# A change to a kernel

A Trainium2 kernel in raw Bass. Each change is traced through the code before it is run; then its result is given, and at the end why.

## The inputs

From the reference program:

~~~python
D_MODEL = 1024
BATCH = 1
SEQ = 1024
DEPTH = 1
D_MIX = D_MODEL
HY_WIDTH = D_MIX // 4
LRU_WIDTH = D_MIX // 4
MLA_HEADS = 8
MLA_V_DIM = (D_MIX - HY_WIDTH - LRU_WIDTH) // MLA_HEADS
MLA_NOPE_DIM = MLA_V_DIM
MLA_ROPE_DIM = MLA_V_DIM // 2
MLA_KV_LORA = 4 * MLA_V_DIM
MLA_Q_LORA = 12 * MLA_V_DIM
ROPE_THETA = 10000.0
Q_BLOCK = 128
HY_ORDER = 2
HY_SHORT_CONV = 3
HY_POS_EMB = 33
HY_FILTER_FFN = 64
HY_FAST_DECAY = 0.3
HY_SLOW_DECAY = 1.5
HY_DECAY_TARGET = 1e-2
LRU_BLOCKS = 4
LRU_BLOCK_WIDTH = LRU_WIDTH // LRU_BLOCKS
LRU_CONV = 4
LRU_C = 8.0
N_EXPERTS = 16
EC_CAPACITY_FACTOR = 2
EXPERT_FF = D_MODEL
EPS = 1e-5
IN_SIZES = [(HY_ORDER + 1) * HY_WIDTH, LRU_WIDTH, LRU_WIDTH, MLA_Q_LORA, MLA_KV_LORA, MLA_ROPE_DIM]
N_IN = sum(IN_SIZES)
IN_SPLITS = [int(v) for v in np.cumsum(IN_SIZES)[:-1]]
kernel_name = "hybrid_hyena_rglru_mla_ecmoe_encoder"
F32 = jnp.float32
~~~

The reference program's inputs, by name, type and shape:

~~~text
x: float32 [1, 1024, 1024]
ln_in_g: float32 [1024]
ln_in_b: float32 [1024]
w_in: float32 [1, 1024, 2336]
hy_conv_w: float32 [1, 3, 768]
hy_conv_b: float32 [1, 768]
hy_ffn_w1: float32 [1, 33, 64]
hy_ffn_b1: float32 [1, 64]
hy_sin_f1: float32 [1, 64]
hy_ffn_w2: float32 [1, 64, 64]
hy_ffn_b2: float32 [1, 64]
hy_sin_f2: float32 [1, 64]
hy_ffn_w3: float32 [1, 64, 1024]
hy_skip: float32 [1, 2, 256]
lru_conv_w: float32 [1, 4, 256]
lru_conv_b: float32 [1, 256]
lru_wa: float32 [1, 2, 4, 64, 64]
lru_ba: float32 [1, 2, 256]
lru_wx: float32 [1, 2, 4, 64, 64]
lru_bx: float32 [1, 2, 256]
lru_lambda: float32 [1, 2, 256]
mla_q_norm_g: float32 [1, 768]
mla_w_uq: float32 [1, 768, 768]
mla_kv_norm_g: float32 [1, 256]
mla_w_ukv: float32 [1, 256, 1024]
group_norm_g: float32 [1, 1024]
w_out: float32 [1, 1024, 1024]
ln_mix_g: float32 [1, 1024]
ln_mix_b: float32 [1, 1024]
router_w: float32 [1, 1024, 16]
exp_w_gate: float32 [1, 16, 1024, 1024]
exp_w_up: float32 [1, 16, 1024, 1024]
exp_w_down: float32 [1, 16, 1024, 1024]
ln_ffn_g: float32 [1, 1024]
ln_ffn_b: float32 [1, 1024]
~~~

## The kernel

This version passes the check below. Parts that the changes do not touch are left out, as marked.

~~~python
import numpy as np
import concourse.bass as bass
from concourse import mybir
from contextlib import ExitStack
F32 = mybir.dt.float32
F32R = mybir.dt.float32r
U32 = mybir.dt.uint32
ALU = mybir.AluOpType
ACT = mybir.ActivationFunctionType
AX = mybir.AxisListType
P = 128
D = 1024
T = 1024
KT = D // P
TT = T // P
HALF = 512
HYW = D // 4
LRW = D // 4
NH, DV, DR = 8, 64, 32
DQ = DV + DR
QL, KVL = 12 * DV, 4 * DV
FFN, POS = 64, 33
NE, CAP = 16, 2 * T // 16
NE2 = 32 + NE
NIN = 3 * HYW + 2 * LRW + QL + KVL + DR
EPS = 1e-5
ALPHA = 2.0 ** 0.25
SCALE = float(DQ) ** -0.5
LRU_C = 8.0
MAGIC = 1.5 * 2.0 ** 23
TWO_PI_HI = 6.28125
TWO_PI_LO = 2.0 * np.pi - 6.28125
PI_IN = 3.1415925
C_HYW, C_HYB, C_LRW, C_LRB = 0, 18, 24, 32
C_BA, C_BX, C_LAM, C_QG, C_KVG = 34, 38, 42, 46, 52
C_GN, C_LG, C_LB, N_PAR = 54, 62, 70, 78
def shape_constants():
# ... lines 38 to 40 left out
    rot = np.eye(P)[partner]
# ... lines 42 to 52 left out
    w = np.pi * (2 * j + 1) / (2.0 * T)
    fall = np.concatenate([w, np.pi - w])
    n = order[:, None]
    tau = (np.arange(HALF) + 0.5)[:, None]
    inv = 1.0 / T
    rope = 10000.0 ** (-np.arange(0, DR, 2, dtype=f32) / f32(DR))
    rang = (np.arange(T, dtype=f32)[:, None] * rope.astype(f32)[None, :]).astype(np.float64).T
    out = {
        "c_tab": tab, "c_pos": z[order].T, "c_win": window[order],
        "c_fc": np.cos(n * w), "c_fs": np.sin(n * w),
        "c_dc": np.cos(tau * fall), "c_ds": np.sin(tau * fall),
        "c_ic": (np.cos(tau * fall) * inv).T, "c_is": (np.sin(tau * fall) * inv).T,
        "c_rot": rot,
        "c_cos": np.concatenate([np.cos(rang), np.cos(rang)] * (P // DR)),
        "c_sin": np.concatenate([-np.sin(rang), np.sin(rang)] * (P // DR)),
    }
    return {k: np.ascontiguousarray(v, dtype=f32) for k, v in out.items()}
def encoder(nc, A, out):
    ctx = ExitStack()
    with ctx:
        def sem(name):
            return ctx.enter_context(nc.semaphore(name))
        WORDS, ARENA_AT = 53200, 16512
        arena = nc.alloc_sbuf_tensor_at("arena", [P, WORDS], F32, offset=ARENA_AT)
        psum = ctx.enter_context(nc.psum_tensor("psum", [P, 8 * HALF], F32))
        def mem(at, *dims, p0=0, p1=P):
            n = int(np.prod(dims))
            assert at + n <= WORDS
            return shaped(arena[p0:p1, at:at + n], dims)
        def shaped(v, dims):
            if len(dims) == 2:
                v = v.rearrange("p (a b) -> p a b", a=dims[0])
            elif len(dims) == 3:
                v = v.rearrange("p (a b c) -> p a b c", a=dims[0], b=dims[1])
            elif len(dims) == 4:
                v = v.rearrange("p (a b c d) -> p a b c d", a=dims[0], b=dims[1], c=dims[2])
            return v
        def parts(at, *dims, p1=P):
            n = int(np.prod(dims))
            both = nc.alloc_sbuf_tensor_at(f"split_at_{at}_{dims[-1]}", [P, 2 * n], F32R, offset=ARENA_AT + 4 * at)
            return shaped(both[0:p1, 0:n], dims), shaped(both[0:p1, n:2 * n], dims), shaped(both[0:p1, 0:n].bitcast(F32), dims)
        def bank(b, n=1, p0=0, p1=P):
            return psum[p0:p1, HALF * b:HALF * (b + n)]
        def dram(name, shape):
            return nc.dram_tensor(name, shape, F32, kind="Internal").ap()
# ... lines 98 to 100 left out
        ident, ones = mem(0, 128), mem(128, 128)
# ... lines 102 to 109 left out
        mv = mem(624, 2, 2)
# ... lines 111 to 119 left out
        idxf_t, gate_t = mem(728, NE), mem(744, NE)
        idx_t = mem(760, NE).bitcast(U32)
        idx_e = mem(704, 4).bitcast(U32)
        gate_e = mem(778, 2)
# ... lines 124 to 163 left out
        rot = mem(784, 128)
# ... lines 165 to 177 left out
        xres, x1t = mem(46032, 2, D), mem(48080, 2, D)
        x1T = [mem(27600, D), mem(52176, D)]
        rw = mem(24528, KT, NE)
        accb = mem(50128, 2, D)
        affT = mem(9168, T // 2, p1=NE2)
        WC, WS = 12, 4
        wraw = mem(28624, WC, 4 * HALF)
        wsplit = [parts(12240 + 4096 * i, 4, HALF) for i in range(WS)]
        xe, xeT, hidT = mem(976, 2, D), parts(3024, KT, CAP), parts(7120, KT, CAP)
        sil, hid, ye = mem(5072, 2, HALF), mem(6096, D), mem(9168, 2, D)
        best, idxs = mem(10192, 4, CAP, p1=NE2), mem(10704, CAP, p1=NE2).bitcast(U32)
        pick = mem(10832, 3, NE)
        gff, bff = mem(28624, D), mem(29648, D)
        fin = mem(16336, TT, D)
        fin_rstd = mem(696, TT)
        s_tab, s_par, s_wint, s_fmat = sem("tables_ld"), sem("params_ld"), sem("window_ld"), sem("filter_mats_ld")
        s_x = [sem(f"x_ld{i}") for i in range(3)]
        s_eps, s_parT, s_parc = sem("eps_set"), sem("params_turned"), sem("params_copied")
        s_fmm, s_arg, s_sin, s_f3 = sem("ffn_psum"), sem("sine_arg"), sem("sine_done"), sem("filter_psum")
        s_hw, s_hab = sem("filter_windowed"), sem("filter_folded")
        s_st, s_sd, s_xn, s_xst, s_xp, s_xT = sem("in_stats"), sem("in_root"), sem("in_normed"), sem("xhat_stored"), sem("x_turned"), sem("xT_done")
        s_dft, s_fodd, s_kf = sem("filter_sums_psum"), sem("filter_odd_copied"), sem("spectra_done")
        s_w = [sem(f"w_in_ld{i}") for i in range(3)]
        s_pj, s_pja, s_pjv = sem("proj_psum"), sem("proj_read_act"), sem("proj_read_dve")
        s_ut, s_uta, s_utv = sem("hyena_turned"), sem("hyena_copied_act"), sem("hyena_copied_dve")
        s_dmat = sem("dft_ld")
# ... lines 204 to 218 left out
        s_gb, s_rw, s_gff = sem("gains_ld"), sem("router_w_ld"), sem("ffn_gains_ld")
        s_xh = [sem(f"xhat_ld{i}") for i in range(2)]
        s_res, s_mix, s_mixu, s_mst, s_msd, s_x1 = sem("residual"), sem("mix_psum"), sem("mix_read"), sem("mix_stats"), sem("mix_root"), sem("x1_done")
        s_x1st, s_acst, s_acc = [sem(f"x1_stored{i}") for i in range(2)], [sem(f"acc_stored{i}") for i in range(2)], sem("acc_scaled")
        s_x1p, s_x1ta, s_x1tv, s_lg = sem("x1_turned"), sem("x1T_act"), sem("x1T_dve"), sem("logits")
        s_rm, s_re, s_aff, s_afT = sem("router_max"), sem("router_exp"), sem("affinity"), sem("affinity_turned")
        s_topk, s_idxp, s_idxc = sem("topk_done"), sem("idx_turned"), sem("idx_ready")
        s_wc, s_wcu = [sem(f"expert_w_ld{c}") for c in range(WC)], sem("expert_w_used")
        s_ie, s_xe = sem("expert_idx"), [sem(f"xe_gathered{i}") for i in range(2)]
        s_xep, s_xea, s_xev = sem("xe_turned"), sem("xeT_act"), sem("xeT_dve")
        s_whi, s_wlo = sem("expert_w_high"), sem("expert_w_split")
        s_sil, s_hid = sem("silu_done"), sem("hidden_done")
        s_ht, s_hta, s_htv = sem("hid_turned"), sem("hidT_act"), sem("hidT_dve")
        s_yea, s_yev, s_sc = sem("ye_act"), sem("ye_dve"), sem("scattered")
        s_fx, s_out = s_wc[0:TT], sem("out_stored")
        s_fst, s_fsd, s_fg, s_fi, s_fn, s_fo = sem("final_stats"), sem("final_root"), sem("final_gained"), sem("final_inverse"), sem("final_normed"), sem("final_done")
        s_dve, s_act, s_pool = sem("dve_chain"), sem("act_chain"), sem("pool_chain")
        def links(eng, chain):
            count = [0]
            def link(ins):
                count[0] += 1
                ins.then_inc(chain, 1)
                eng.wait_ge(chain, count[0])
            return link
        def tokens(ap):
            return ap.rearrange("(t p) d -> p t d", p=P)
        def rows(ap):
            return ap.rearrange("(k p) n -> p k n", p=P)
        def flat(ap3):
            return ap3.rearrange("p a b -> p (a b)")
        def reverse(m, a, b):
            return u_hy[:, m, T - 1 - a:T - 1 - b:-1]
# ... lines 251 to 254 left out
        PROJ = ([(P * m, P) for m in range(10)] + [(KV0 + P * m, P) for m in range(2)] + [(KR0, DR)]
                + [(CQ0 + P * m, P) for m in range(6)])
        N_HY, I_LR, I_LG, I_KV, I_KR, I_CQ = 6, 6, 8, 10, 12, 13
        CHUNKS = [(256 * c, 256) for c in range(5)] + [(KV0, 256), (KR0, DR)] + [(CQ0 + 256 * c, 256) for c in range(3)]
        LAST = [1, 3, 5, 7, 9, 11, 12, 14, 16, 18]
        def chunk_of(i):
            return min(c for c in range(len(CHUNKS)) if LAST[c] >= i)
        def proj_bank(i):
            return 2 * (i % 2) if i < N_HY else 6 if i < I_LG else 4 + 2 * (i % 2)
        def proj_before(i):
            return max([j for j in range(i) if proj_bank(j) == proj_bank(i)], default=None)
        def dve_reads(i):
            return sum(j not in (I_LG, I_LG + 1, I_KR) for j in range(i + 1))
        def act_read(i):
            if i in (I_KV, I_KV + 1):
                return s_sq, i - I_KV + 1
            return (s_sq, i - I_CQ + 3) if i >= I_CQ else (s_pja, min(i, I_KV) + 1)
        HEADS = [("key", i) for i in range(4)] + [("rope", 0), ("query", 0), ("rope", 1), ("query", 1), ("query", 2), ("query", 3)]
        U_HEAD0 = HEADS.index(("query", 0))
        N_UNIT = NH * TT
        WOUT_AT = [TT * h + qt for h in range(3, 7) for qt in (5, 7)]
        GROUPS_AT = [N_UNIT - 7, N_UNIT - 5, N_UNIT - 3, N_UNIT - 2]
        def heads_bank(u):
            return 4 + 2 * (u % 2)
        def dve_heads(u):
            return sum(kind != "rope" for kind, _ in HEADS[:u + 1])
        block = ctx.enter_context(nc.Block())
        @block.sync
        def _(sp):
# ... lines 284 to 316 left out
            def load_w(c):
                c0, w = CHUNKS[c]
                if c >= 3:
                    sp.wait_ge(s_pj, LAST[c - 3] + 1)
                sp.dma_start(win_w[:, c % 3, :, 0:w], w_in[:, :, c0:c0 + w]).then_inc(s_w[c % 3], 16)
# ... lines 322 to 332 left out
            for dst, name, n_k, d0 in ((wq, "mla_w_uq", 6, 0), (wqr, "mla_w_uq", 6, DV), (wk, "mla_w_ukv", 2, 0), (wv, "mla_w_ukv", 2, DV)):
                w = dst.shape[2] // NH
                for k in range(n_k):
                    src = A[name][0, P * k:P * k + P, :].rearrange("p (h n) -> p h n", h=NH)[:, :, d0:d0 + w]
                    sp.dma_start(dst[:, k, :].rearrange("p (h n) -> p h n", h=NH), src).then_inc(s_mw, 16)
            sp.wait_ge(s_z, 8)
            for dst, name in ((rot, "c_rot"), (cos_t, "c_cos"), (sin_t, "c_sin")):
                sp.dma_start(dst, A[name]).then_inc(s_rope, 16)
            load_w(5)
            sp.wait_ge(s_zero, 1)
# ... lines 343 to 356 left out
            for dst, src in ((gin, A["ln_in_g"]), (bin_, A["ln_in_b"]), (gmix, A["ln_mix_g"][0]), (bmix, A["ln_mix_b"][0])):
                sp.dma_start(dst, src.partition_broadcast(P)).then_inc(s_gb, 16)
            for i in range(2):
                sp.dma_start(xres[:, i, :], xh_tok[:, i, :]).then_inc(s_xh[i], 16)
            sp.wait_ge(s_oT, TT)
            sp.dma_start(rw, rows(A["router_w"][0])).then_inc(s_rw, 16)
            def load_chunk(e, c):
                if c < 8:
                    half, kind, k = c // 4, ("exp_w_gate", "exp_w_up")[c % 4 // 2], c % 2
                else:
                    half, kind, k = c % 2, "exp_w_down", (c - 8) // 2
                w = A[kind][0]
                w = w[e] if isinstance(e, int) else w[bass.ds(e, 1)].rearrange("a k n -> (a k) n")
                src = w[HALF * k:HALF * k + HALF, HALF * half:HALF * half + HALF]
                sp.dma_start(wraw[:, c].rearrange("p (k n) -> p k n", k=4), rows(src)).then_inc(s_wc[c], 16)
# ... lines 372 to 378 left out
            sp.wait_ge(s_mix, TT)
            for c in range(1, 8):
                load_chunk(0, c)
            sp.wait_ge(s_lg, TT)
            for i in range(2):
                sp.wait_ge(s_acst[i], 16 * TT // 2)
            for c in range(8, WC):
                load_chunk(0, c)
            with sp.Fori(1, NE) as e:
                for c in range(WC):
                    sp.wait_ge(s_wlo, WC * e + (c + 1 - WC))
                    load_chunk(e, c)
            sp.wait_ge(s_wlo, WC * (NE - 1) + 1)
            for dst, name in ((gff, "ln_ffn_g"), (bff, "ln_ffn_b")):
                sp.dma_start(dst, A[name][0].partition_broadcast(P)).then_inc(s_gff, 16)
            sp.wait_ge(s_sc, 16 * NE)
            for i in range(TT):
                sp.dma_start(fin[:, i, :], acc_tok[:, i, :]).then_inc(s_fx[i], 16)
            for i in range(TT):
                sp.wait_ge(s_fo, i + 1)
                sp.dma_start(out_tok[:, i, :], fin[:, i, :]).then_inc(s_out, 16)
            sp.wait_ge(s_out, 16 * TT)
        @block.gpsimd
        def _(pool):
            link = links(pool, s_pool)
            pool.memset(eps, EPS).then_inc(s_eps, 1)
            for nt in range(8):
                pool.wait_ge(s_hw, nt + 1)
                fwd, bwd = hw[:, nt % 2, 0:HALF], hw[:, nt % 2, HALF:]
                if nt == 0:
                    link(pool.memset(bwd[0:1, :], 0.0))
                pool.tensor_tensor(hf[:, nt, 0, :], fwd, bwd, ALU.add)
                pool.tensor_tensor(hf[:, nt, 1, :], fwd, bwd, ALU.subtract).then_inc(s_hab, 1)
            pool.wait_ge(s_z, 8)
            pool.memset(lruw, 0.0).then_inc(s_zero, 1)
            pool.memset(kr, 0.0).then_inc(s_zero, 1)
            pool.wait_ge(s_gb, 64)
            for i in range(TT):
                res = xres[:, i % 2, :]
                pool.wait_ge(s_xh[i % 2], 16 * (i // 2 + 1))
                link(pool.tensor_tensor(res, res, gin, ALU.mult))
                pool.tensor_tensor(res, res, bin_, ALU.add).then_inc(s_res, 1)
            def gather(e, n):
                copied, col = 2 * e + 2, slice(e, e + 1) if isinstance(e, int) else bass.ds(e, 1)
                pool.tensor_copy(idx_e[:, n:n + 1], idx_t[:, col]).then_inc(s_ie, 1)
                pool.tensor_copy(gate_e[:, n % 2:n % 2 + 1], gate_t[:, col]).then_inc(s_ie, 1)
                pool.wait_ge(s_ie, copied)
                if not isinstance(e, int):
                    pool.tensor_tensor(idle[:, 0:1], eps, eps, ALU.add)
                pool.indirect_dma_start(xe[:, n % 2, :], None, x1_dram,
                                        bass.IndirectOffsetOnAxis(ap=idx_e[:, n:n + 1], axis=0)).then_inc(s_xe[n % 2], 16)
            def finish(e, n, more):
                pool.wait_ge(s_yea, e + 1)
                pool.wait_ge(s_yev, e + 1)
                if more:
                    gather(e + 2, (n + 2) % 4)
                if not (isinstance(e, int) and e == 0):
                    pool.wait_ge(s_sc, 16 * e)
                if not isinstance(e, int):
                    pool.tensor_tensor(idle[:, 1:2], eps, eps, ALU.add)
                pool.indirect_dma_start(acc_dram, bass.IndirectOffsetOnAxis(ap=idx_e[:, n:n + 1], axis=0),
                                        ye[:, n % 2, :], None, compute_op=ALU.add).then_inc(s_sc, 16)
            for c in range(WS):
                _, lo, hi = wsplit[c]
                pool.wait_ge(s_whi, c + 1)
                pool.tensor_tensor(flat(lo), wraw[:, c], flat(hi), ALU.subtract).then_inc(s_wlo, 1)
            for i in range(2):
                pool.wait_ge(s_x1st[i], 16 * TT // 2)
                pool.wait_ge(s_acst[i], 16 * TT // 2)
            pool.wait_ge(s_idxc, 1)
            gather(0, 0)
            gather(1, 1)
            finish(0, 0, True)
            finish(1, 1, True)
            with pool.Fori(0, (NE - 4) // 4) as group:
                for i in range(2, 6):
                    finish(4 * group + i, i % 4, True)
            finish(NE - 2, (NE - 2) % 4, False)
            finish(NE - 1, (NE - 1) % 4, False)
            pool.wait_ge(s_gff, 32)
            for i in range(TT):
                pool.wait_ge(s_fn, i + 1)
                pool.tensor_tensor(fin[:, i, :], fin[:, i, :], bff, ALU.add).then_inc(s_fo, 1)
        @block.scalar
        def _(act):
            link = links(act, s_act)
            a = act.activation
            def sines(layer):
                for j in range(2):
                    act.wait_ge(s_arg, 2 * layer + j + 1)
                    h = slice(HALF * j, HALF * j + HALF)
                    a((h1, h2)[layer][:, h], warg[:, h], ACT.Sin).then_inc(s_sin, 1)
            def in_root(i):
                act.wait_ge(s_st, i + 1)
                a(sd[:, i % 2:i % 2 + 1], mv[:, i % 2, 1:2], ACT.Sqrt, bias=eps).then_inc(s_sd, 1)
            def x_copy(i):
                act.wait_ge(s_xp, i + 1)
                src = bank(4 + 2 * (i % 2), 2)
                for k in range(KT):
                    ins = a(xT[:, k, P * i:P * i + P], src[:, P * k:P * k + P], ACT.Identity,
                            scale=par[:, C_LG + k:C_LG + k + 1], bias=par[:, C_LB + k:C_LB + k + 1])
                ins.then_inc(s_xT, 1)
# ... lines 481 to 496 left out
            for jt in range(4):
                act.wait_ge(s_dft, jt + 1)
                if jt:
                    act.wait_ge(s_kf, 4 * jt)
                a(fodd[:, 0, :], bank(4 * (jt % 2) + 1), ACT.Copy).then_inc(s_fodd, 1)
                a(fodd[:, 1, :], bank(4 * (jt % 2) + 3), ACT.Copy).then_inc(s_fodd, 1)
            def hy_copy(m):
                act.wait_ge(s_ut, 2 * m + 1)
                a(g_hy[:, m // 2, :, 0, P * (m % 2):P * (m % 2) + P],
                  bank(4).rearrange("p (i c) -> p i c", i=4), ACT.Copy).then_inc(s_uta, 1)
            act.wait_ge(s_xst, 16 * TT)
            for m in range(N_HY):
# ... lines 509 to 516 left out
            def odd_copies(o):
                for i in range(4):
                    act.wait_ge(s_inv, 4 * o + i + 1)
                    if i or o:
                        act.wait_ge(s_z, 4 * o + i)
                    a(odd, bank(i)[:, HYW:], ACT.Copy).then_inc(s_od, 1)
            def lr_centre(c):
                act.wait_ge(s_pj, I_LR + c + 1)
                a(xr[:, c, :], bank(6, 2), ACT.Identity, scale=par[:, C_LRW + 4 + c:C_LRW + 5 + c],
                  bias=par[:, C_LRB + c:C_LRB + c + 1]).then_inc(s_pja, 1)
# ... lines 527 to 559 left out
            def squares(i, n):
                act.wait_ge(s_pj, i + 1)
                if n:
                    act.wait_ge(s_ssq, n)
                a(sq, bank(proj_bank(i), 2), ACT.Square).then_inc(s_sq, 1)
            def rms_root(dst, n, k):
                act.wait_ge(s_ssq, n)
                a(dst, bank(2, 2), ACT.Sqrt, scale=1.0 / k, bias=eps).then_inc(s_rsd, 1)
# ... lines 568 to 591 left out
            def heads_copy(u):
                act.wait_ge(s_hp, u + 1)
                kind, i = HEADS[u]
                if kind == "rope":
                    if i:
                        act.wait_ge(s_qro, 1)
                    dst, src = qrope, bank(heads_bank(u), 2)
                else:
                    at = (k_at if kind == "key" else q_at)[i // 2]
                    dst, src = at[0:DV, 2 * i % 4, :], bank(heads_bank(u), 2, 0, DV)
                a(dst, src, ACT.Copy).then_inc(s_hpa, 1)
            def head_high(h, part):
                if h >= 2:
                    act.wait_ge(s_qk, TT * (h - 1))
                if part == 0:
                    a(qs[h % 2][0][0:DQ, :], q_at[h // 4][:, h % 4, :], ACT.Copy).then_inc(s_qkh, 1)
                else:
                    a(ks[h % 2][0][0:DV, :], k_at[h // 4][:, h % 4, :], ACT.Copy).then_inc(s_qkh, 1)
            def rotary_high(slot):
                a(ks[slot][0][DV:DQ, :], kr[DV:DQ, :], ACT.Copy).then_inc(s_qkh, 1)
            def probs_copy(n):
                act.wait_ge(s_tr, 2 * n + 1)
                if n >= 2:
                    act.wait_ge(s_pv, n - 1)
                a(pT[:, n % 2, 0:HALF], bank(4), ACT.Copy).then_inc(s_pta, 1)
# ... lines 617 to 629 left out
            for n in range(NH * TT):
# ... lines 631 to 646 left out
                if n in GROUPS_AT:
                    g, c = divmod(GROUPS_AT.index(n), 2)
                    act.wait_ge(s_qkl, 2 * NH + 2)
                    act.wait_ge(s_rb, 3)
                    a((y_hy, y_lru)[g][0][:, c, :], (yT_hy, hs)[g][:, c, :], ACT.Copy).then_inc(s_yh, 1)
            probs_copy(NH * TT - 1)
            def y_copy(t):
                act.wait_ge(s_oT, t + 1)
                o4 = bank(6 + t % 2).rearrange("p (c t) -> p c t", c=4)
                a(y_at[0][0][:, :, P * t:P * t + P], o4[:, 0:2, :], ACT.Copy)
                a(y_at[1][0][:, :, P * t:P * t + P], o4[:, 2:4, :], ACT.Copy).then_inc(s_yh, 1)
            for t in range(TT + 1):
                if t < TT:
                    act.wait_ge(s_ov, NH * TT - TT + t + 1)
                    link(a(o_sq, o_at[:, t, :], ACT.Square, accum_out=ass[:, t:t + 1]))
                    a(asd[:, t:t + 1], ass[:, t:t + 1], ACT.Sqrt, scale=1.0 / (NH * DV), bias=eps).then_inc(s_osd, 1)
                if t:
                    y_copy(t - 1)
            def router_exp(i):
                act.wait_ge(s_rm, i + 1)
                a(aff[:, i % 4, 32 * (i // 4):32 * (i // 4) + NE], bank(6)[:, NE * (i % 2):NE * (i % 2) + NE], ACT.Exp, bias=rmx[:, i % 2:i % 2 + 1],
                  accum_out=rsm[:, i % 2:i % 2 + 1]).then_inc(s_re, 1)
            for i in range(TT + 2):
                if i < TT:
                    act.wait_ge(s_mst, i + 1)
                    a(sd[:, i % 2:i % 2 + 1], mv[:, i % 2, 1:2], ACT.Sqrt, bias=eps).then_inc(s_msd, 1)
                    act.wait_ge(s_x1, i + 1)
                    if i >= 2:
                        act.wait_ge(s_acst[i % 2], 16 * (i // 2))
                    else:
                        act.wait_ge(s_yl, 2)
                    a(accb[:, i % 2, :], x1t[:, i % 2, :], ACT.Copy, scale=ALPHA).then_inc(s_acc, 1)
                    act.wait_ge(s_acc, i + 1)
                    act.dma_start(acc_tok[:, i, :], accb[:, i % 2, :]).then_inc(s_acst[i % 2], 16)
                if 1 <= i <= TT:
                    act.wait_ge(s_x1p, 2 * i - 1)
                    if i >= 3:
                        act.wait_ge(s_lg, i - 2)
                    a(x1T[(i - 1) % 2][:, 0:HALF], bank(4), ACT.Copy).then_inc(s_x1ta, 1)
                if i >= 2:
                    router_exp(i - 2)
            def high(e, c):
                act.wait_ge(s_wc[c], 16 * e + 16)
                if not (isinstance(e, int) and WC * e + c < WS):
                    act.wait_ge(s_wcu, WC * e + (c + 1 - WS))
                a(flat(wsplit[c % WS][0]), wraw[:, c], ACT.Copy).then_inc(s_whi, 1)
            def turned(dst, b, bank_, event, n, done):
                act.wait_ge(event, n)
                a(flat(dst[0])[:, HALF * b:HALF * b + HALF], bank(bank_), ACT.Copy).then_inc(done, 1)
            def expert(e, slot, first, last):
                for c in range(WC):
                    ahead = c + WS - 1
                    if (ahead < WC or not last) and not (first and slot == 0 and ahead < WS):
                        high(e + ahead // WC, ahead % WC)
                    if c in (1, 5):
                        act.wait_ge(s_wcu, WC * e + (c + 1))
                        a(sil[:, c // 4, :], bank(c // 2), ACT.Silu).then_inc(s_sil, 1)
                    if c in (5, 8):
                        turned(hidT, c // 8, 4, s_ht, 2 * e + c // 8 + 1, s_hta)
                    if c in (7, 9) and not last:
                        turned(xeT, c // 9, 5, s_xep, 2 * e + 2 + c // 9 + 1, s_xea)
                    if c == 10:
                        act.wait_ge(s_wcu, WC * e + 11)
                        if not first:
                            act.wait_ge(s_sc, 16 * e - 16)
                        a(ye[:, slot, 0:HALF], bank(6), ACT.Copy, scale=gate_e[:, slot:slot + 1]).then_inc(s_yea, 1)
            for i in range(2):
                act.wait_ge(s_x1st[i], 16 * TT // 2)
            act.wait_ge(s_lg, TT)
            act.wait_ge(s_mixu, TT)
            act.wait_ge(s_x1, TT)
            for c in range(WS):
                high(0, c)
            act.wait_ge(s_idxc, 1)
# ... lines 721 to 729 left out
            for i in range(TT):
                act.wait_ge(s_fst, i + 1)
                a(sd[:, i % 2:i % 2 + 1], mv[:, i % 2, 1:2], ACT.Sqrt, bias=eps).then_inc(s_fsd, 1)
                act.wait_ge(s_fi, i + 1)
                act.wait_ge(s_fg, i + 1)
                a(fin[:, i, :], fin[:, i, :], ACT.Copy, scale=fin_rstd[:, i:i + 1]).then_inc(s_fn, 1)
        @block.tensor
        def _(pe):
            mm = pe.matmul
            def x_turn(i):
                pe.wait_ge(s_xn, i + 1)
                if i >= 2:
                    pe.wait_ge(s_xT, i - 1)
                for k in range(KT):
                    ins = pe.transpose(bank(4 + 2 * (i % 2), 2)[:, P * k:P * k + P], xr_in[:, i % 3, P * k:P * k + P], ident)
                ins.then_inc(s_xp, 1)
# ... lines 746 to 748 left out
            pe.wait_ge(s_par, 16 * 20)
            pe.transpose(bank(0)[:, 0:N_PAR], prow, ident[0:N_PAR, 0:N_PAR]).then_inc(s_parT, 1)
            pe.transpose(bank(1, p1=FFN)[:, 0:4], frow, ident[0:4, 0:4]).then_inc(s_parT, 1)
            pe.wait_ge(s_parc, 2)
            for j in range(2):
                mm(bank(j, p1=FFN), w1, pos_t[:, HALF * j:HALF * j + HALF], start=True, stop=True).then_inc(s_fmm, 1)
            x_turn(2)
            for j in range(2):
                pe.wait_ge(s_sin, j + 1)
                mm(bank(j, p1=FFN), w2, h1[:, HALF * j:HALF * j + HALF], start=True, stop=True).then_inc(s_fmm, 1)
            x_turn(3)
            for nt in range(8):
# ... lines 761 to 796 left out
            def hy_turn(m):
                pe.wait_ge(s_pjv, m + 1)
                for half in range(2):
                    if m:
                        pe.wait_ge((s_uta, s_utv)[half], m)
                    for i in range(4):
                        t0 = HALF * half + P * i
                        ins = pe.transpose(bank(4 + half)[:, P * i:P * i + P], u_hy[:, m, t0:t0 + P], ident)
                    ins.then_inc(s_ut, 1)
# ... lines 806 to 851 left out
            def gates(q):
                d, c = divmod(q, 2)
                if q == 0:
                    pe.wait_ge(s_lw, 16 * 16)
                    pe.wait_ge(s_hyc, 2)
                    pe.wait_ge(s_pjv, dve_reads(I_LR + 1))
                for j in range(2):
                    if 2 * q + j:
                        pe.wait_ge(s_gact, 2 * q + j)
                    for g in range(2):
                        ins = mm(bank(g), lruw[:, 4 * d + 2 * g + c, :], xr[:, c, HALF * j:HALF * j + HALF], start=True, stop=True)
                    ins.then_inc(s_gmm, 1)
            def sum_squares(n, first, last):
                if n == 2 or n == 8:
                    pe.wait_ge(s_rsd, 1 if n == 2 else 2)
                pe.wait_ge(s_sq, n + 1)
                for j in range(2):
                    ins = mm(bank(2 + j), ones, sq[:, HALF * j:HALF * j + HALF], start=first, stop=last)
                ins.then_inc(s_ssq, 1)
# ... lines 871 to 944 left out
            def probs_turn(n):
                pe.wait_ge(s_exp, n + 1)
                if n == 0:
                    pe.wait_ge(s_hpa, len(HEADS))
                    pe.wait_ge(s_hpv, dve_heads(len(HEADS) - 1))
                for b in range(2):
                    if n:
                        pe.wait_ge((s_pta, s_ptv)[b], n)
                    for k in range(4):
                        ins = pe.transpose(bank(4 + b)[:, P * k:P * k + P], p_at[:, n % 2, HALF * b + P * k:HALF * b + P * k + P], ident)
                    ins.then_inc(s_tr, 1)
            def pv(n):
                h = n // TT
                pe.wait_ge(s_pta, n + 1)
                pe.wait_ge(s_ptv, n + 1)
                if n:
                    pe.wait_ge(s_ov, n)
                for k in range(KT):
                    ins = mm(bank(7)[:, DV * (n % 2):DV * (n % 2) + DV], pT[:, n % 2, P * k:P * k + P], v_at[:, k, DV * h:DV * h + DV],
                             start=(k == 0), stop=(k == KT - 1))
                ins.then_inc(s_pv, 1)
            scores(0)
            N = NH * TT
# ... lines 968 to 975 left out
            def y_turn(t):
                pe.wait_ge(s_on, t + 1)
                if t >= 2:
                    pe.wait_ge(s_yl, 4 + t - 1)
                for c in range(4):
                    ins = pe.transpose(bank(6 + t % 2)[:, P * c:P * c + P], o_at[:, t, P * c:P * c + P], ident)
                ins.then_inc(s_oT, 1)
            def x1_turn(i):
                pe.wait_ge(s_x1, i + 1)
                for b in range(2):
                    if i:
                        pe.wait_ge((s_x1ta, s_x1tv)[b], i)
                    for k in range(4):
                        ins = pe.transpose(bank(4 + b)[:, P * k:P * k + P], x1t[:, i % 2, HALF * b + P * k:HALF * b + P * k + P], ident)
                    ins.then_inc(s_x1p, 1)
            def logits(i):
                pe.wait_ge(s_x1ta, i + 1)
                pe.wait_ge(s_x1tv, i + 1)
                if i == 0:
                    pe.wait_ge(s_rw, 16)
                if i:
                    pe.wait_ge(s_re, i)
                for k in range(KT):
                    ins = mm(bank(6)[:, NE * (i % 2):NE * (i % 2) + NE], x1T[i % 2][:, P * k:P * k + P], rw[:, k, :], start=(k == 0), stop=(k == KT - 1))
                ins.then_inc(s_lg, 1)
# ... lines 1001 to 1029 left out
            ins.then_inc(s_idxp, 1)
            def xe_turn(e, slot, b, bank_):
                if b == 0:
                    pe.wait_ge(s_xe[slot], 16 if isinstance(e, int) and e < 2 else 8 * e + (16 if slot == 0 else 8))
                for k in range(4):
                    ins = pe.transpose(bank(bank_)[:, P * k:P * k + P], xe[:, slot, HALF * b + P * k:HALF * b + P * k + P], ident)
                ins.then_inc(s_xep, 1)
            def hid_turn(e, b):
                if b:
                    pe.wait_ge(s_htv, 2 * e + 1)
                pe.wait_ge(s_hid, 2 * e + b + 1)
                for k in range(4):
                    ins = pe.transpose(bank(4)[:, P * k:P * k + P], hid[:, HALF * b + P * k:HALF * b + P * k + P], ident)
                ins.then_inc(s_ht, 1)
            def expert(e, slot, last):
                zero = isinstance(e, int) and e == 0
                for c in range(WC):
                    if c < 8:
                        out_bank, src, k0 = c // 2, xeT, 4 * (c % 2)
                    else:
                        out_bank, src, k0 = 6 + c % 2, hidT, 4 * ((c - 8) // 2)
                    if c == 0:
                        pe.wait_ge(s_xev, 2 * e + 2)
                    if c in (0, 2, 4, 6) and not zero:
                        pe.wait_ge(s_hid, 2 * e + c // 4 - 1)
                    if c in (8, 10):
                        pe.wait_ge(s_htv, 2 * e + c // 10 + 1)
                    if c in (8, 9) and not zero:
                        pe.wait_ge((s_yea, s_yev)[c - 8], e)
                    pe.wait_ge(s_wlo, WC * e + (c + 1))
                    whi, wlo = wsplit[c % WS][0:2]
                    first, last_k = k0 == 0, k0 + 3
                    for k in range(k0, k0 + 4):
                        mm(bank(out_bank), src[0][:, k, :], whi[:, k % 4, :], start=(k == 0), stop=False)
                        mm(bank(out_bank), src[0][:, k, :], wlo[:, k % 4, :], start=False, stop=False)
                        ins = mm(bank(out_bank), src[1][:, k, :], whi[:, k % 4, :], start=False, stop=(k == KT - 1))
                    ins.then_inc(s_wcu, 1)
                    if c == 5:
                        hid_turn(e, 0)
                    if c == 8:
                        hid_turn(e, 1)
                    if c == 7 and not last:
                        if zero:
                            pe.wait_ge(s_xev, 2)
                        xe_turn(e + 1, 1 - slot, 0, 5)
                    if c == 9 and not last:
                        pe.wait_ge(s_xev, 2 * e + 3)
                        xe_turn(e + 1, 1 - slot, 1, 5)
            pe.wait_ge(s_idxc, 1)
            xe_turn(0, 0, 0, 4)
            xe_turn(0, 0, 1, 5)
            expert(0, 0, False)
            expert(1, 1, False)
            with pe.Fori(2, NE - 2, 2) as e:
                expert(e, 0, False)
                expert(e + 1, 1, False)
            expert(NE - 2, 0, False)
            expert(NE - 1, 1, True)
        @block.vector
        def _(v):
            link = links(v, s_dve)
            stt, tt, ts = v.scalar_tensor_tensor, v.tensor_tensor, v.tensor_scalar
            def sine_args(layer):
                for j in range(2):
                    w, n = warg[:, HALF * j:HALF * j + HALF], turns[:, HALF * j:HALF * j + HALF]
                    v.wait_ge(s_fmm, 2 * layer + j + 1)
                    link(ts(w, bank(j, p1=FFN), fpar[:, 2 * layer:2 * layer + 1], fpar[:, 2 * layer + 1:2 * layer + 2], ALU.add, ALU.mult))
                    link(ts(n, w, 1.0 / (2.0 * np.pi), MAGIC, ALU.mult, ALU.add))
                    link(ts(n, n, MAGIC, None, ALU.subtract))
                    link(stt(w, n, -TWO_PI_HI, w, ALU.mult, ALU.add))
                    link(stt(w, n, -TWO_PI_LO, w, ALU.mult, ALU.add))
                    ts(w, w, PI_IN, -PI_IN, ALU.min, ALU.max).then_inc(s_arg, 1)
            def stats(x, st_, mv_):
                v.bn_stats(st_[:, 0:6], x[:, 0:HALF])
                link(v.bn_stats(st_[:, 6:12], x[:, HALF:D]))
                return v.bn_aggr(mv_, st_)
            def norm_rows(x, root, inv, mv_):
                link(v.reciprocal(inv, root))
                return ts(x, x, mv_[:, 0:1], inv, ALU.subtract, ALU.mult)
            def in_norm(i):
                v.wait_ge(s_x[i % 3], 16 * (i // 3 + 1))
                x, b = xr_in[:, i % 3, :], i % 2
                stats(x, st[:, b, :], mv[:, b, :]).then_inc(s_st, 1)
                v.wait_ge(s_sd, i + 1)
                norm_rows(x, sd[:, b:b + 1], rstd[:, b:b + 1], mv[:, b, :]).then_inc(s_xn, 1)
            for i in range(3):
                in_norm(i)
# ... lines 1117 to 1133 left out
            def by_order(ap):
                return ap.rearrange("p (o c) -> p o c", o=2)
            for jt in range(4):
                b0 = 4 * (jt % 2)
                v.wait_ge(s_fodd, 2 * jt + 2)
                for part in range(2):
                    even, oddp = by_order(bank(b0 + 2 * part)), by_order(fodd[:, part, :])
                    tt(kf[:, :, jt, part, :], even, oddp, ALU.add).then_inc(s_kf, 1)
                    if part == 0:
                        tt(kf[:, :, 4 + jt, part, :], even, oddp, ALU.subtract).then_inc(s_kf, 1)
                    else:
                        tt(kf[:, :, 4 + jt, part, :], oddp, even, ALU.subtract).then_inc(s_kf, 1)
            def hy_copy(m):
                v.wait_ge(s_ut, 2 * m + 2)
                v.tensor_copy(g_hy[:, m // 2, :, 1, P * (m % 2):P * (m % 2) + P], bank(5).rearrange("p (i c) -> p i c", i=4)).then_inc(s_utv, 1)
# ... lines 1149 to 1162 left out
            def lr_taps(c):
                v.wait_ge(s_pja, I_LR + c + 1)
                x, y = xr[:, c, :], bank(6, 2)
                w = [par[:, C_LRW + 2 * k + c:C_LRW + 2 * k + c + 1] for k in range(4)]
                link(stt(x[:, 2:], y[:, 0:T - 2], w[0], x[:, 2:], ALU.mult, ALU.add))
                link(stt(x[:, 1:], y[:, 0:T - 1], w[1], x[:, 1:], ALU.mult, ALU.add))
                stt(x[:, 0:T - 1], y[:, 1:], w[3], x[:, 0:T - 1], ALU.mult, ALU.add).then_inc(s_pjv, 1)
# ... lines 1170 to 1246 left out
            def latent(i, dst, gcol):
                v.wait_ge(*act_read(i))
                ts(dst, bank(proj_bank(i), 2), gcol, None, ALU.mult).then_inc(s_pjv, 1)
# ... lines 1250 to 1274 left out
            def heads_copy(u):
                kind, i = HEADS[u]
                at = (k_at if kind == "key" else q_at)[i // 2]
                v.wait_ge(s_hp, u + 1)
                v.tensor_copy(at[0:DV, (2 * i + 1) % 4, :], bank(heads_bank(u), 2, DV, P)).then_inc(s_hpv, 1)
            def rope(i):
                v.wait_ge(s_krm, 2 + i)
                tt(rtmp, bank(2, 2), sin_t, ALU.mult)
                link(tt(qrope, qrope, cos_t, ALU.mult))
                for h in range(4):
                    rows_ = slice(DR * h, DR * h + DR)
                    ins = tt(q_at[i][DV:DQ, h, :], qrope[rows_, :], rtmp[rows_, :], ALU.add)
                ins.then_inc(s_qro, 1)
            def head_low(h, part):
                v.wait_ge(s_qkh, (1 if h == 0 else 2 * h + 3) + part)
                if part == 0:
                    _, lo, hi = qs[h % 2]
                    tt(lo[0:DQ, :], q_at[h // 4][:, h % 4, :], hi[0:DQ, :], ALU.subtract).then_inc(s_qkl, 1)
                else:
                    _, lo, hi = ks[h % 2]
                    tt(lo[0:DV, :], k_at[h // 4][:, h % 4, :], hi[0:DV, :], ALU.subtract).then_inc(s_qkl, 1)
            def rotary_low(slot):
                v.wait_ge(s_qkh, 3 + slot)
                _, lo, hi = ks[slot]
                tt(lo[DV:DQ, :], kr[DV:DQ, :], hi[DV:DQ, :], ALU.subtract).then_inc(s_qkl, 1)
# ... lines 1300 to 1314 left out
            def row_max(n):
                v.wait_ge(s_qk, n + 1)
                link(v.tensor_reduce(mx[:, n % 2:n % 2 + 1], bank(2 * (n % 2), 2), AX.X, ALU.max))
                ts(nm[:, n % 2:n % 2 + 1], mx[:, n % 2:n % 2 + 1], -SCALE, None, ALU.mult).then_inc(s_nm, 1)
            def probs_copy(n):
                v.wait_ge(s_tr, 2 * n + 2)
                if n >= 2:
                    v.wait_ge(s_pv, n - 1)
                v.tensor_copy(pT[:, n % 2, HALF:], bank(5)).then_inc(s_ptv, 1)
            def output(n):
                h, qt = divmod(n, TT)
                v.wait_ge(s_pv, n + 1)
                link(v.reciprocal(rinv[:, n % 2:n % 2 + 1], rsum[:, n % 4:n % 4 + 1]))
                ts(o_at[:, qt, DV * h:DV * h + DV], bank(7)[:, DV * (n % 2):DV * (n % 2) + DV], rinv[:, n % 2:n % 2 + 1], None, ALU.mult).then_inc(s_ov, 1)
            N = NH * TT
# ... lines 1330 to 1353 left out
            def y_copy(t):
                v.wait_ge(s_yh, 4 + t + 1)
                o4 = bank(6 + t % 2).rearrange("p (c t) -> p c t", c=4)
                for half, (_, lo, hi) in enumerate(y_at):
                    ins = tt(lo[:, :, P * t:P * t + P], o4[:, 2 * half:2 * half + 2, :], hi[:, :, P * t:P * t + P], ALU.subtract)
                ins.then_inc(s_yl, 1)
# ... lines 1360 to 1366 left out
            def router(i):
                b, b1 = i % 2, i % 2 + 1
                lgt = bank(6)[:, NE * b:NE * b + NE]
                v.wait_ge(s_lg, i + 1)
                v.tensor_reduce(rmx[:, b:b1], lgt, AX.X, ALU.max, negate=True).then_inc(s_rm, 1)
                v.wait_ge(s_re, i + 1)
                link(v.reciprocal(rri[:, b:b1], rsm[:, b:b1]))
                e_ = aff[:, i % 4, 32 * (i // 4):32 * (i // 4) + NE]
                ts(e_, e_, rri[:, b:b1], None, ALU.mult).then_inc(s_aff, 1)
            link(v.memset(aff, 0.0))
            for i in range(TT + 2):
                if i < TT:
# ... lines 1379 to 1387 left out
                    v.wait_ge(s_mixu, i + 1)
                    stats(x, st[:, b, :], mv[:, b, :]).then_inc(s_mst, 1)
                    v.wait_ge(s_msd, i + 1)
                    link(v.reciprocal(rstd[:, b:b + 1], sd[:, b:b + 1]))
                    link(stt(x, x, mv[:, b, 0:1], gmix, ALU.subtract, ALU.mult))
                    stt(x, x, rstd[:, b:b + 1], bmix, ALU.mult, ALU.add).then_inc(s_x1, 1)
                if 1 <= i <= TT:
                    v.wait_ge(s_x1p, 2 * i)
# ... lines 1396 to 1411 left out
            for i in range(2):
                ins = v.tensor_copy(best[:, 2 + i, ::-1], best[:, i, :])
            ins.then_inc(s_topk, 1)
            v.wait_ge(s_idxp, 1)
            b4 = bank(4)[:, 0:4 * NE2].rearrange("p (i e) -> p i e", i=4)
# ... lines 1417 to 1423 left out
            link(tt(hi_a, hi_a, first, ALU.mult))
            tt(idx_t, hi_a, hi_i, ALU.add).then_inc(s_idxc, 1)
            def low(e, c):
                v.wait_ge(s_whi, WC * e + (c + 1))
                _, lo, hi = wsplit[c % WS]
                tt(flat(lo), wraw[:, c], flat(hi), ALU.subtract).then_inc(s_wlo, 1)
            def turned(dst, b, bank_, high_done, n, done):
                v.wait_ge(high_done, n)
                h = slice(HALF * b, HALF * b + HALF)
                tt(flat(dst[1])[:, h], bank(bank_), flat(dst[2])[:, h], ALU.subtract).then_inc(done, 1)
            def expert(e, slot, first, last):
                for c in range(WC):
                    ahead = c + WS - 1
                    if (ahead < WC or not last) and not (first and slot == 0 and ahead < WS):
                        low(e + ahead // WC, ahead % WC)
                    if c in (3, 7):
                        f = c // 4
                        v.wait_ge(s_sil, 2 * e + f + 1)
                        v.wait_ge(s_wcu, WC * e + (c + 1))
                        tt(hid[:, HALF * f:HALF * f + HALF], sil[:, f, :], bank(c // 2), ALU.mult).then_inc(s_hid, 1)
                    if c in (5, 8):
                        turned(hidT, c // 8, 4, s_hta, 2 * e + c // 8 + 1, s_htv)
                    if c in (7, 9) and not last:
                        turned(xeT, c // 9, 5, s_xea, 2 * e + 2 + c // 9 + 1, s_xev)
                    if c == 11:
                        v.wait_ge(s_wcu, WC * e + WC)
                        if not first:
                            v.wait_ge(s_sc, 16 * e - 16)
                        ts(ye[:, slot, HALF:], bank(7), gate_e[:, slot:slot + 1], None, ALU.mult).then_inc(s_yev, 1)
            v.wait_ge(s_wlo, WS)
            for b in range(2):
                turned(xeT, b, 4 + b, s_xea, b + 1, s_xev)
            expert(0, 0, True, False)
            expert(1, 1, True, False)
            with v.Fori(2, NE - 2, 2) as e:
                expert(e, 0, False, False)
                expert(e + 1, 1, False, False)
            expert(NE - 2, 0, False, False)
            expert(NE - 1, 1, False, True)
            v.wait_ge(s_gff, 32)
            for i in range(TT):
                x, b = fin[:, i, :], i % 2
                v.wait_ge(s_fx[i], 16 * NE + 16)
                stats(x, st[:, b, :], mv[:, b, :]).then_inc(s_fst, 1)
                v.wait_ge(s_fst, i + 1)
                stt(x, x, mv[:, b, 0:1], gff, ALU.subtract, ALU.mult).then_inc(s_fg, 1)
                v.wait_ge(s_fsd, i + 1)
                v.reciprocal(fin_rstd[:, i:i + 1], sd[:, b:b + 1]).then_inc(s_fi, 1)
_INS = ["x", "ln_in_g", "ln_in_b", "w_in", "hy_conv_w", "hy_conv_b", "hy_ffn_w1", "hy_ffn_b1", "hy_sin_f1",
        "hy_ffn_w2", "hy_ffn_b2", "hy_sin_f2", "hy_ffn_w3", "hy_skip", "lru_conv_w", "lru_conv_b", "lru_wa", "lru_ba",
        "lru_wx", "lru_bx", "lru_lambda", "mla_q_norm_g", "mla_w_uq", "mla_kv_norm_g", "mla_w_ukv", "group_norm_g",
        "w_out", "ln_mix_g", "ln_mix_b", "router_w", "exp_w_gate", "exp_w_up", "exp_w_down", "ln_ffn_g", "ln_ffn_b"]
def kernel(**inputs):
    import numpy as _np
    import concourse.bacc as _bacc
    from concourse import mybir as _mybir
    from concourse.bass_utils import run_bass_kernel_spmd as _run
    nc = _bacc.Bacc("TRN2", target_bir_lowering=False, num_devices=1)
# ... lines 1482 to 1484 left out
    aps = {name: nc.dram_tensor(f"in_{name}", a.shape, _mybir.dt.from_np(a.dtype), kind="ExternalInput").ap()
           for name, a in given.items()}
    out = nc.dram_tensor("out_0", (1, T, D), F32, kind="ExternalOutput").ap()
# ... lines 1488 to 1491 left out
~~~

## The check

Each version is built for the chip and then run in the instruction-level simulator with its race detector on. The run must end, and the outputs must be finite and agree with the reference within bounds. A version can fail by a data race, a semaphore race, a deadlock, NaN or inf, wrong values, a read of memory that it has not written, or a refusal by the build. The simulator fills memory that was never written with NaN and refuses most reads of bytes that still belong to an earlier tile. The race detector takes semaphore waits and drains, with what follows from them, as order. Queue order serves between TensorE's matmuls and transposes, except in the row-tile case below; on another engine it does not order a compute instruction's write after an earlier compute instruction's read, whatever the distance. It also counts as data races, when nothing orders them, two engines on one PSUM bank and 32-partition quadrant, reads included; two matmuls from different row tiles of one tiling mode into one bank and quadrant; and two Pool instructions in which different Q7 cores both read or both write the same 16 partitions, the cores being counted from each operand's start partition. A wait on an engine's compute instruction covers its earlier compute instructions. Most reads of SBUF or PSUM bytes last written under another tensor's name are refused, padding included.

## Change 1, to the kernel above

~~~diff
--- before.py
+++ after.py
@@ -62,7 +62,7 @@
         "c_fc": np.cos(n * w), "c_fs": np.sin(n * w),
         "c_dc": np.cos(tau * fall), "c_ds": np.sin(tau * fall),
         "c_ic": (np.cos(tau * fall) * inv).T, "c_is": (np.sin(tau * fall) * inv).T,
-        "c_rot": rot,
+        "c_rot": rot, "c_iota": np.arange(T)[None, :],
         "c_cos": np.concatenate([np.cos(rang), np.cos(rang)] * (P // DR)),
         "c_sin": np.concatenate([-np.sin(rang), np.sin(rang)] * (P // DR)),
     }
@@ -187,8 +187,11 @@
         sil, hid, ye = mem(5072, 2, HALF), mem(6096, D), mem(9168, 2, D)
         best, idxs = mem(10192, 4, CAP, p1=NE2), mem(10704, CAP, p1=NE2).bitcast(U32)
         pick = mem(10832, 3, NE)
-        gff, bff = mem(28624, D), mem(29648, D)
-        fin = mem(16336, TT, D)
+        fin = mem(28624, TT, D)
+        gff, bff = mem(36816, D), mem(37840, D)
+        picks = nc.alloc_sbuf_tensor_at("last_picks", [P, T], F32R, offset=ARENA_AT + 4 * 38864)
+        iota = mem(39888, T)
+        yef = parts(40912, D)
         fin_rstd = mem(696, TT)
         s_tab, s_par, s_wint, s_fmat = sem("tables_ld"), sem("params_ld"), sem("window_ld"), sem("filter_mats_ld")
         s_x = [sem(f"x_ld{i}") for i in range(3)]
@@ -231,6 +234,7 @@
         s_ht, s_hta, s_htv = sem("hid_turned"), sem("hidT_act"), sem("hidT_dve")
         s_yea, s_yev, s_sc = sem("ye_act"), sem("ye_dve"), sem("scattered")
         s_fx, s_out = s_wc[0:TT], sem("out_stored")
+        s_xf = sem("final_psum")
         s_fst, s_fsd, s_fg, s_fi, s_fn, s_fo = sem("final_stats"), sem("final_root"), sem("final_gained"), sem("final_inverse"), sem("final_normed"), sem("final_done")
         s_dve, s_act, s_pool = sem("dve_chain"), sem("act_chain"), sem("pool_chain")
         def links(eng, chain):
@@ -388,10 +392,10 @@
                 for c in range(WC):
                     sp.wait_ge(s_wlo, WC * e + (c + 1 - WC))
                     load_chunk(e, c)
-            sp.wait_ge(s_wlo, WC * (NE - 1) + 1)
-            for dst, name in ((gff, "ln_ffn_g"), (bff, "ln_ffn_b")):
+            sp.wait_ge(s_wlo, WC * (NE - 1) + 7)
+            for dst, name in ((iota, "c_iota"), (gff, "ln_ffn_g"), (bff, "ln_ffn_b")):
                 sp.dma_start(dst, A[name][0].partition_broadcast(P)).then_inc(s_gff, 16)
-            sp.wait_ge(s_sc, 16 * NE)
+            sp.wait_ge(s_sc, 16 * (NE - 1))
             for i in range(TT):
                 sp.dma_start(fin[:, i, :], acc_tok[:, i, :]).then_inc(s_fx[i], 16)
             for i in range(TT):
@@ -454,8 +458,7 @@
                 for i in range(2, 6):
                     finish(4 * group + i, i % 4, True)
             finish(NE - 2, (NE - 2) % 4, False)
-            finish(NE - 1, (NE - 1) % 4, False)
-            pool.wait_ge(s_gff, 32)
+            pool.wait_ge(s_gff, 48)
             for i in range(TT):
                 pool.wait_ge(s_fn, i + 1)
                 pool.tensor_tensor(fin[:, i, :], fin[:, i, :], bff, ALU.add).then_inc(s_fo, 1)
@@ -705,7 +708,11 @@
                         turned(hidT, c // 8, 4, s_ht, 2 * e + c // 8 + 1, s_hta)
                     if c in (7, 9) and not last:
                         turned(xeT, c // 9, 5, s_xep, 2 * e + 2 + c // 9 + 1, s_xea)
-                    if c == 10:
+                    if c >= 10 and last:
+                        act.wait_ge(s_wcu, WC * e + (c + 1))
+                        cols = slice(HALF * (c - 10), HALF * (c - 10) + HALF)
+                        a(yef[0][:, cols], bank(c - 4), ACT.Copy, scale=gate_e[:, slot:slot + 1]).then_inc(s_yea, 1)
+                    elif c == 10:
                         act.wait_ge(s_wcu, WC * e + 11)
                         if not first:
                             act.wait_ge(s_sc, 16 * e - 16)
@@ -1085,6 +1092,21 @@
                 expert(e + 1, 1, False)
             expert(NE - 2, 0, False)
             expert(NE - 1, 1, True)
+            pe.wait_ge(s_topk, 2)
+            for i in range(TT):
+                pe.wait_ge(s_fx[i], 16 * NE + 16)
+                if i >= 4:
+                    pe.wait_ge(s_fg, i - 3)
+                for j in range(2):
+                    if i == 3:
+                        pe.wait_ge(s_yev, NE + 1)
+                    mm(bank(2 * (i % 4) + j), ident, fin[:, i, HALF * j:HALF * j + HALF], start=True, stop=False)
+                for j in range(2):
+                    pe.wait_ge(s_yev, NE + j)
+                    out_, pick_i, cols = bank(2 * (i % 4) + j), picks[:, P * i:P * i + P], slice(HALF * j, HALF * j + HALF)
+                    mm(out_, pick_i, yef[0][:, cols], start=False, stop=False)
+                    ins = mm(out_, pick_i, yef[1][:, cols], start=False, stop=True)
+                ins.then_inc(s_xf, 1)
         @block.vector
         def _(v):
             link = links(v, s_dve)
@@ -1445,7 +1467,15 @@
                         turned(hidT, c // 8, 4, s_hta, 2 * e + c // 8 + 1, s_htv)
                     if c in (7, 9) and not last:
                         turned(xeT, c // 9, 5, s_xea, 2 * e + 2 + c // 9 + 1, s_xev)
-                    if c == 11:
+                    if c == 8 and last:
+                        v.wait_ge(s_gff, 48)
+                        link(v.tensor_copy(idxf_t[:, 0:1], idx_t[:, NE - 1:NE]))
+                        ts(picks[:, :], iota, idxf_t[:, 0:1], None, ALU.is_equal).then_inc(s_topk, 1)
+                    if c >= 10 and last:
+                        v.wait_ge(s_yea, NE - 1 + c - 9)
+                        cols = slice(HALF * (c - 10), HALF * (c - 10) + HALF)
+                        stt(yef[1][:, cols], bank(c - 4), gate_e[:, slot:slot + 1], yef[2][:, cols], ALU.mult, ALU.subtract).then_inc(s_yev, 1)
+                    elif c == 11:
                         v.wait_ge(s_wcu, WC * e + WC)
                         if not first:
                             v.wait_ge(s_sc, 16 * e - 16)
@@ -1460,13 +1490,12 @@
                 expert(e + 1, 1, False, False)
             expert(NE - 2, 0, False, False)
             expert(NE - 1, 1, False, True)
-            v.wait_ge(s_gff, 32)
             for i in range(TT):
-                x, b = fin[:, i, :], i % 2
-                v.wait_ge(s_fx[i], 16 * NE + 16)
+                x, b = bank(2 * (i % 4), 2), i % 2
+                v.wait_ge(s_xf, i + 1)
                 stats(x, st[:, b, :], mv[:, b, :]).then_inc(s_fst, 1)
                 v.wait_ge(s_fst, i + 1)
-                stt(x, x, mv[:, b, 0:1], gff, ALU.subtract, ALU.mult).then_inc(s_fg, 1)
+                stt(fin[:, i, :], x, mv[:, b, 0:1], gff, ALU.subtract, ALU.mult).then_inc(s_fg, 1)
                 v.wait_ge(s_fsd, i + 1)
                 v.reciprocal(fin_rstd[:, i:i + 1], sd[:, b:b + 1]).then_inc(s_fi, 1)
 _INS = ["x", "ln_in_g", "ln_in_b", "w_in", "hy_conv_w", "hy_conv_b", "hy_ffn_w1", "hy_ffn_b1", "hy_sin_f1",
~~~

### Trace

1. The hunks, in order.
- `c_iota`, a [1, T] constant, is added.
- Layout: `fin` moves to word 28624, `gff` to 36816 and `bff` to 37840. New are `picks` (F32R, 38864), `iota` (39888) and `yef` (F32R pair, 40912).
- Semaphore `s_xf` is added.
- Sync: the `s_wlo` threshold goes from `WC*(NE-1)+1` to `+7`, a third DMA joins `s_gff`, and `s_sc` goes from `16*NE` to `16*(NE-1)`.
- Pool: the last scatter is removed and `s_gff` is awaited at 48.
- Scalar: for the last expert, c = 10 and 11 write `yef[0]` from banks 6 and 7.
- Tensor: a final loop over banks 0 to 7 adds identity times `fin` and picks times `yef`.
- Vector: `picks` is built at c = 8, `yef[1]` is written at c = 10 and 11, and the final norm reads PSUM.

2. Layout against `wraw`. Chunk c lies at 28624 + 2048c. `fin` (28624 to 36816) is chunks 0-3, `gff` and `bff` are chunk 4, `picks` and `iota` are chunk 5, and `yef` (40912 to 42960) is chunk 6. All of it stays below 53200. The gate `s_wlo >= 187` means `low(15, 6)` is done. Each `low` follows its `high` through `s_whi`, so both readers of chunks 0-6 are finished before the new DMAs start.

3. Is the Vector write of `picks` ordered after Vector's own read of chunk 5? Queue order does not serve here. `v.wait_ge(s_gff, 48)` waits for all three DMAs, which Sync issues after `s_wlo >= 187`, and `low(15, 5)` is at 186. The order holds. That wait cannot block: `low(15, 6)` is issued at c = 3 and the wait is at c = 8.

4. `yef[0]` in chunk 6: Scalar waits for `s_wcu >= 191`. TensorE reached that only after `s_wlo >= 191`, past both reads of chunk 6. Vector writes `yef[1]` after `s_yea >= 16`, so it inherits the same chain. At c = 11 the values are `s_wcu >= 192` and `s_yea >= 17`. After expert 14 `s_yea` and `s_yev` stand at 15, so they count 16 and 17, which are the values that TensorE awaits (`NE + j`).

5. PSUM banks at the end of expert 15. Bank 6 is complete at `s_wcu` 191 and bank 7 at 192. Scalar reads bank 6, then Vector reads it after `s_yea` 16 while Scalar may be on bank 7. Those are different banks. Banks 0-3 were read before `s_hid` 32, which `hid_turn(15, 1)` awaits. Bank 4 is covered by `s_htv >= 32` before c = 10, and bank 5 by `s_xev >= 32` at the start of expert 15. In the new loop i = 0 waits for `s_yev >= 17` before i = 1 begins, so banks 6 and 7 at i = 3 are free. At i = 4, `s_fg >= 1` frees banks 0 and 1; at i = 7, `s_fg >= 4` frees 6 and 7.

6. Arithmetic. `picks[slot, token]` is 1 where the slot's token index equals `iota`. As the stationary operand it sends each slot's row to its token. The high part plus `bank*gate - hi` gives the gated output. The identity product uses `start=True` and clears that bank's written bits; the four later products carry `start=False`. This follows the Trainium skill's PSUM page on the first matmul of a group. The `stt` forms take one PSUM tensor input, which is legal.

7. Accumulator reads: scatters 0 to 14 are serialised by `pool.wait_ge(s_sc, 16 * e)`, and together give 240. Sync waits for 240 before reading `acc_tok`. No scatter 15 exists to race with it. Pool's wait for 48 and its `bff` read are covered.

8. Semaphore reuse: `s_fx` is `s_wc[0:TT]`, so the load of `fin[:, i, :]` increments the semaphore of weight chunk i, for i = 0 to 7. Can a `fin` load share its semaphore with a weight load still in flight? The weight waits for expert 15 are `act.wait_ge(s_wc[c], 16 * e + 16)`, that is 256. For c = 0 to 6, `s_wlo >= 187` implies that wait has been passed. For c = 7 it does not: `low(15, 7)` gives 188.

9. Does `s_sc >= 240` supply the missing edge? Scatter 14 needs `s_yea >= 15` and `s_yev >= 15`. Vector issues the latter at c = 11 of expert 14, after `low(15, 2)` (c + 3 = 14). Nothing there reaches `high(15, 7)`, which Scalar issues at c = 4 of expert 15. Sync issued `load_chunk(15, 7)` earlier, but never waits on its completion. The three `s_gff` DMAs are not awaited by Sync either.

10. So `load_chunk(15, 7)` and the load of `fin[:, 7, :]` can both be in flight on `s_wc[7]`, which starts from 240. Scalar's wait for 256 can then be met by a mixture of their increments. The Trainium skill's DMA page warns of exactly this: each engine's completion increments separately, and two DMAs in flight on one semaphore can satisfy the wait before the first has fully landed. Before the change, Sync's `s_sc >= 16*NE` required all of expert 15 to finish first; lowering it to 240 removed that edge. `WC * (NE - 1) + 7` covers the bytes overwritten (chunks 0-6), but not the eighth semaphore.

11. Remaining places. `s_topk >= 2` follows the single printed earlier increment. The `fin` write by Vector follows `s_xf`, hence TensorE's read. The reuse of `mv` and `sd` keeps the `s_fst`, `s_fg`, `s_fsd` chain. The left-out lines of the tail do not bear on `s_wc[7]`: the Sync lines deciding it are printed.

12. Weighing: memory, banks, values and progress all close. The open item is the wait on `s_wc[7]` at 256 in `high(15, 7)`, unordered against the increments of the `fin[:, 7, :]` load. In timing the weight load will probably have landed long before, so values may come out right; but no wait or drain establishes the order that the race detector asks for. The forecast is a semaphore race on `expert_w_ld7`.

Verdict before the run: it fails with a semaphore race (chance of passing: 14 in 100).

### Result

The version failed with a semaphore race.

~~~text
SemaphoreRace: SP (I-349) increments semaphore 222:expert_w_ld7 from 256 to 272 and is not ordered after Activation (I-1959)'s wait for it >= 256, which can be met by SP (I-320) (incremented it to 256) and also by this update: on hardware the wait may pass after either.
~~~

## Trying a fix

Step 10 found this fault: SP I-349, the `fin[:, 7, :]` load, raises `expert_w_ld7` to 272 unordered after Activation I-1959's wait for 256, `high(15, 7)`; SP I-320 is expert 15's weight load. The repair can put that wait first: gate Sync on `low(15, 7)`, count 188.

~~~diff
--- before.py
+++ after.py
@@ -393,5 +393,5 @@
                     sp.wait_ge(s_wlo, WC * e + (c + 1 - WC))
                     load_chunk(e, c)
-            sp.wait_ge(s_wlo, WC * (NE - 1) + 7)
+            sp.wait_ge(s_wlo, WC * (NE - 1) + 8)
             for dst, name in ((iota, "c_iota"), (gff, "ln_ffn_g"), (bff, "ln_ffn_b")):
                 sp.dma_start(dst, A[name][0].partition_broadcast(P)).then_inc(s_gff, 16)
~~~

`low(15, 7)` raises `s_wlo` to 188 only after `high(15, 7)` has passed its wait for 256, so every load of `fin` follows the waits on `s_wc[0]` to `s_wc[7]`. No deadlock should follow: Vector issues `low(15, 7)` at c = 4, before its `s_gff` wait at c = 8, and nothing under it needs Sync's later loads. A second fault in the new PSUM tail, hidden so far, is the remaining risk; the printed bank and count chains appear closed. Chance of passing: 88 in 100.

The patched version passed the check.

The run confirms that the wait for 188 removes the race and that no second fault shows in the simulator; the patched version was not run on a chip. The patch cures the fault. It gives up the overlap of the `iota`, `gff` and `bff` loads with the split of chunk 7, which those loads never needed. A separate wait for 188 just before the `fin` loads would keep that overlap.

## Why change 1 failed

The rule behind the message: an increment that a wait did not count must be ordered after the wait, or after the increments that it counted. The `fin` load had neither order. Before the change, `sp.wait_ge(s_sc, 16 * NE)` needed scatter 15, hence all of Scalar's expert 15. On a chip, where neither version was run, `high` could copy chunk 7 partly stale.

The trace in hindsight. Steps 8 to 10 decided it and hold: the alias `s_wc[0:TT]`, and a gate that stops one short of `low(15, 7)`. The result settles the doubt over `s_wc[7]` that step 12 left open. The patched version passes with one count raised by one, so the simulator found no fault in the layout, banks, accumulator reads and final sum that steps 2 to 7 and 11 checked.

To carry over. When a lowered wait lets DMAs issue earlier and they reuse another stream's semaphores, check for every reused semaphore that the new increments are ordered after the last wait on its old count, or after the increments that this wait counted, and not only that the overwritten bytes are free.
